# A change to a kernel

A Trainium2 kernel in raw Bass. Each change is traced through the code before it is run; then its result is given, and at the end why.

## The inputs

From the reference program:

~~~python
D_MODEL = 1024
BATCH = 1
SEQ = 512
DEPTH = 2
DEC_BATCH = 1
DEC_SEQ = 64
PAST_LEN = 512
CHUNK = 64
N_META = 16
Q_BLOCK = 128
N_EVEN = (DEPTH + 1) // 2
N_ODD = DEPTH // 2
HG_HEADS = 4
HG_DK = 128
HG_DV = 128
HG_QK = HG_HEADS * HG_DK
HG_VO = HG_HEADS * HG_DV
FOX_HEADS = 4
FOX_DH = 128
FOX_W = FOX_HEADS * FOX_DH
FOX_FORGET_INIT = 2.0
EVEN_IN = 2 * HG_QK + 2 * HG_VO + 3 * FOX_W + FOX_HEADS
EVEN_OUT = HG_VO + FOX_W
MLA_HEADS = 8
MLA_Q_LORA = 512
MLA_KV_LORA = 256
MLA_NOPE = 128
MLA_ROPE = 64
MLA_V = 128
ODD_IN = MLA_Q_LORA + MLA_KV_LORA + MLA_ROPE
ROPE_BASE = 10000.0
N_EXPERTS = 16
N_GROUPS = 4
EXPERTS_PER_GROUP = N_EXPERTS // N_GROUPS
TOP_K = 2
D_EXPERT = 256
ALPHA = (2 * DEPTH) ** 0.25
BETA = (8 * DEPTH) ** -0.25
LN_EPS = 1e-5
RMS_EPS = 1e-6
kernel_name = 'hybrid_streaming_encoder_step'
~~~

The reference program's inputs, by name, type and shape:

~~~text
x_prompt: float32 [1, 512, 1024]
x_sample: float32 [1, 64, 1024]
state_hgrn2: float32 [1, 1, 4, 128, 128]
cache_fox_k: float32 [1, 1, 512, 4, 128]
cache_fox_v: float32 [1, 1, 512, 4, 128]
cache_fox_logf: float32 [1, 1, 512, 4]
cache_mla_ckv: float32 [1, 1, 512, 256]
cache_mla_kpe: float32 [1, 1, 512, 64]
meta_tokens: float32 [16, 1024]
even_w_in: float32 [1, 1024, 3588]
hg_lb_logits: float32 [3, 512]
hg_norm_g: float32 [1, 4, 128]
fox_forget_bias: float32 [1, 4]
even_w_out: float32 [1, 1024, 1024]
mla_w_in: float32 [1, 1024, 832]
mla_q_norm_g: float32 [1, 512]
mla_kv_norm_g: float32 [1, 256]
mla_w_uq: float32 [1, 512, 1536]
mla_w_uk: float32 [1, 256, 8, 128]
mla_w_uv: float32 [1, 256, 8, 128]
mla_w_out: float32 [1, 1024, 1024]
ln_mix_g: float32 [2, 1024]
ln_mix_b: float32 [2, 1024]
ln_ffn_g: float32 [2, 1024]
ln_ffn_b: float32 [2, 1024]
router_w: float32 [1024, 16]
router_bias: float32 [16]
moe_w_gate: float32 [2, 16, 1024, 256]
moe_w_up: float32 [2, 16, 1024, 256]
moe_w_down: float32 [2, 16, 256, 1024]
~~~

## The kernel

This version passes the check below. Parts that the changes do not touch are left out, as marked.

~~~python
from contextlib import ExitStack
import numpy as np
import concourse.bass as bass
from concourse import mybir
F32 = mybir.dt.float32
BF16 = mybir.dt.bfloat16
I32 = mybir.dt.int32
ALU = mybir.AluOpType
ACT = mybir.ActivationFunctionType
AX = mybir.AxisListType.X
D = 1024
KD = D // 128
SEQ, NS, NM, PAST = 512, 64, 16, 512
TILES = [128, 128, 128, 128, NS + NM]
NT = len(TILES)
TOK = sum(TILES)
PAD = 128 * NT
META0 = SEQ + NS
HH, FH, MH = 4, 4, 8
# ... lines 20 to 26 left out
NEG = -1e30
# ... lines 28 to 33 left out
def shape_constants():
    s = np.arange(128)[:, None]
    t = np.arange(128)[None, :]
    parts = {}
# ... lines 38 to 45 left out
    for i in range(4):
        pos[i] = NM + 128 * i + np.arange(128)
    pos[4, :NS] = PAST + np.arange(NS)
    pos[4, NS:NS + NM] = np.arange(NM)
    inv = np.float32(10000.0) ** (-np.arange(32, dtype=np.float32) / np.float32(32))
    ang = pos[:, :, None] * inv.astype(np.float32)[None, None, :]
    parts["cos"] = np.cos(ang).astype(np.float32).transpose(1, 0, 2).reshape(128, NT * 32)
    parts["sin"] = np.sin(ang).astype(np.float32).transpose(1, 0, 2).reshape(128, NT * 32)
    valid = np.ones((128, NT), np.float32)
    valid[NS + NM:, 4] = 0
    parts["valid"] = valid
    parts["prio4"] = np.broadcast_to(4.0 - np.arange(4), (128, 4))
    parts["prio16"] = np.broadcast_to(16.0 - np.arange(16), (128, 16))
    parts["base"] = np.broadcast_to(128.0 * np.arange(16), (128, 16))
    s3 = s[:, :, None]
    lev = []
    for L in LEVELS:
# ... lines 63 to 71 stand in the diff
    parts["m_own_fox"] = np.where(same & (c80 <= s), 0, NEG)
    parts["m_own_mla"] = np.where(same, 0, NEG)
    parts["before"] = (s < t).astype(np.float32)
    parts["ones"] = np.ones((128, 128), np.float32)
    parts["tok"] = np.stack([np.broadcast_to(np.arange(NT), (128, NT)),
                             np.broadcast_to(s, (128, NT))], 2).reshape(128, 2 * NT)
    where, n = {}, 0
    for name, a in parts.items():
        where[name] = (n, n + a.shape[1])
        n += a.shape[1]
    blob = np.concatenate([np.ascontiguousarray(a, np.float32) for a in parts.values()], 1)
    return blob, where
class Signal:
    def __init__(self, sem, keys, step=1):
        self.sem = sem
        self.at = {k: (n + 1) * step for n, k in enumerate(keys)}
        self.total = len(self.at) * step
# ... lines 89 to 92 left out
        self.eng, self.sem, self.n = eng, sem, 0
# ... lines 94 to 103 left out
def build_step(nc, const_where, consts, a, o):
# ... lines 105 to 110 left out
    with ctx:
        def sb(name, shape, dt=F32):
            return ctx.enter_context(nc.sbuf_tensor(name, shape, dt))
        def sem(name):
            return ctx.enter_context(nc.semaphore(name))
        def signal(name, keys, step=1):
            return Signal(sem(name), keys, step)
# ... lines 118 to 121 left out
        identb = sb("identb", [128, 128], BF16)
        iotab = sb("iotab", [128, 128], BF16)
        def const(name):
            lo, hi = const_where[name]
            return cst[:, lo:hi] if lo < n_f32 else cstb[:, lo - n_f32:hi - n_f32]
        ident, reset = const("ident"), const("reset")
# ... lines 128 to 134 left out
        xr = sb("xr", [128, 2, D])
        rb = sb("rb", [128, 2, D])
        lng = sb("lng", [128, 2, D])
# ... lines 138 to 144 stand in the diff
            c = cursor[0]
            cursor[0] += n
            assert cursor[0] <= 768
            return small[:, c:c + n]
        psum = [ctx.enter_context(nc.psum_tensor(f"pair{p}", [128, 1024], F32)) for p in range(4)]
        class Region:
            def __init__(self, start=0):
                self.n = start
            def take(self, words):
                v = arena[:, self.n:self.n + words]
                self.n += words
                assert self.n <= ARENA, self.n
                return v
        r0 = Region()
        fq = r0.take(4 * TOK).rearrange("p (h t) -> p h t", h=4)
        KCOL = NM + TOK
        fkT = r0.take(4 * KCOL).rearrange("p (h t) -> p h t", h=4)
# ... lines 162 to 177 left out
        ft = rb[:, :, :].rearrange("p b n -> p (b n)")[:, 0:3 * PAD].rearrange("p (b t) -> p b t", b=3)
        hgn = xr[:, 0, 0:512]
        consts_in = arena[:, 0:n_all - n_f32]
        r1 = Region(hg_start)
        fv = r1.take(NT * 512).rearrange("p (i n) -> p i n", i=NT)
        kpT = r1.take(4 * PAST).rearrange("p (h t) -> p h t", h=4)
        vp = r1.take(4 * 512).rearrange("p (j n) -> p j n", j=4)
        fks = r1.take(2 * 512).rearrange("p (b n) -> p b n", b=2)
        kps = r1.take(4 * 512).rearrange("p (b n) -> p b n", b=4)
        nfb = r1.take(2 * 592).rearrange("p (s t) -> p s t", s=2)
        lf = r1.take(PAST + TOK)
# ... lines 189 to 204 stand in the diff
        knpT = r2.take(4 * PAST).rearrange("p (k t) -> p k t", k=4)
        r3 = Region(r2.n)
        mv_ = r2.take(9 * 512).rearrange("p (j n) -> p j n", j=9)
        assert r2.n <= ARENA - ATT
# ... lines 209 to 212 left out
        assert r3.n <= r2.n
        r3 = Region(r2.n - 4608 - 4 * PAST)
        pst = r3.take(4 * 384).rearrange("p (b n) -> p b n", b=4)
        rtmp = arena[:, ARENA - ATT:ARENA - ATT + 1024].rearrange("p (b n) -> p b n", b=4)
        qng = arena[:, ARENA - ATT + 1024:ARENA - ATT + 1024 + 768]
# ... lines 218 to 240 left out
        amax, nmax, rsum, rinv = col(3), col(3), col(3), col(3)
# ... lines 242 to 284 left out
        fox_units = [("fox", h, i) for h in range(FH) for i in range(NT)]
        mla_units = [("mla", h, i) for h in range(MH) for i in range(NT)]
        att_units = fox_units + mla_units
# ... lines 288 to 355 left out
            def sem(self, key):
                return self.of[pair_of[key]].sem
            def __getitem__(self, key):
                return self.of[pair_of[key]][key]
        pe_full = Pairs("full")
        ps_free = Pairs("free")
        before = {}
# ... lines 363 to 369 left out
        def filled(eng, key):
            eng.wait_ge(*pe_full[key])
# ... lines 372 to 416 left out
        st_hg = signal("hg_states_stored", ["all"], 32)
        fk_st = [signal(f"fox_k_stored{b}", [(i, p) for i in range(b, NT, 2)
                                             for p in range(2 if i == 4 else 1)], 16) for b in range(2)]
        fv_st = signal("fox_v_stored", ["all"], 16 * 6)
# ... lines 421 to 423 left out
        fv_sb = Written(lambda i: ("fv", i))
# ... lines 425 to 427 left out
        lf_st = signal("logf_stored", ["all"], 48)
        kp_sb = Written(lambda j: ("kp", j))
        N_ATT = len(att_units)
        mx_sb = signal("row_max_ready", list(range(N_ATT)))
        ex_fox = signal("fox_probs_written", list(range(len(fox_units))))
        class Exps:
# ... lines 434 to 440 stand in the diff
        lnk = [(s, i) for s in range(4) for i in range(NT)]
        xr_in = [signal(f"residual_loaded{i}", [(s, i, c) for s in range(4)
                                                for c in range(2 if (s == 0 and i == 4) else 1)], 16)
# ... lines 444 to 450 left out
        lng_in = signal("ln_params_loaded", list(range(4)), 32)
# ... lines 452 to 461 left out
        mi_st = [signal(f"mla_stored{b}", [(i, c) for i in range(b, NT, 2)
                                           for c in range(4 if i == 4 else 2)], 16) for b in range(2)]
        pt_sb = Written(lambda j: ("pt", j))
        qp_sb = signal("q_rope_written", list(range(NT)))
# ... lines 466 to 497 left out
        for name, c, slot, last in (("f", 1, 0, ("f", 3)), ("v", 2, 2, ("v", 4)), ("q", 0, 4, ("q", 3)),
                                    ("g", 3, 2, ("g", 4)), ("fq", 4, 2, ("fq", 3)), ("fk", 5, 0, ("fk", 4)),
                                    ("fv", 6, 4, ("fv", 4))):
# ... lines 501 to 534 left out
        down_d = a["moe_w_down"].rearrange("l e (k p) n -> (l e) p k n", p=128)
        def mixed(k, i):
            src = mixT[:, k, :] if k < 4 else xT[:, k, :]
# ... lines 538 to 543 stand in the diff
            n = NM + 128 * (i + 1)
            return (512, [(512, n)]) if n <= 512 else (512 - n // 2, [(512 - n // 2, n // 2), (512, n // 2)])
        def row_dst(i, prompt, sample):
            if i < 4:
                return [((0, 128), prompt[NM + 128 * i:NM + 128 * i + 128, :])]
            return [((0, NS), sample[:, :]), ((NS, NS + NM), prompt[0:NM, :])]
        def pairs(view, L):
            part = list(view.ap[0])
# ... lines 552 to 556 left out
        def _(sp):
            def load_item(n):
                name, slot, _, src, _, view = items[n]
                for last in earlier_users(n):
                    sp.wait_ge(*pe_full[last])
                sp.dma_start(view, src).then_inc(w_in[slot].sem, 16)
# ... lines 563 to 570 left out
            sp.dma_start(x_in[0:NS, 4, :], a["x_sample"][0]).then_inc(x_loaded[4].sem, 16)
            sp.dma_start(x_in[NS:NS + NM, 4, :], a["meta_tokens"]).then_inc(x_loaded[4].sem, 16)
            for n in range(n_items0):
                load_item(n)
            for l in range(2):
                last_att = 19 if l == 0 else N_ATT - 1
                sp.wait_ge(*oT_ps[last_att])
                if l == 0:
                    sp.wait_ge(*fv_st["all"])
                    for b in range(2):
                        sp.wait_ge(fk_st[b].sem, fk_st[b].total)
                    sp.wait_ge(*st_hg["all"])
                    sp.wait_ge(*lf_st["all"])
                else:
                    for b in range(2):
                        sp.wait_ge(mi_st[b].sem, mi_st[b].total)
                load_expert(l, 2)
                load_expert(l, 3)
                sp.wait_ge(*pe_full[("wo", l, 4)])
# ... lines 590 to 626 left out
            for s in (st_hg, fv_st, lf_st, *fk_st, *mi_st, *x_st, *y_st):
                sp.wait_ge(s.sem, s.total)
        @block.gpsimd
        def _(pool):
# ... lines 631 to 634 left out
            def inverse_root(dst, src, eps, done):
                P, n = src.shape
                chain(pool.tensor_scalar(src, src, eps, None, ALU.add))
                pool.tensor_tensor(dst, src, neg_half[0:P, 0:n], ALU.pow).then_inc(done.sem, 1)
# ... lines 639 to 644 left out
            for u, (h, i) in enumerate(units):
# ... lines 646 to 648 left out
                if u >= 2:
                    pool.wait_ge(*pe_full[("A", u - 2)])
                for n, L in enumerate(LEVELS):
                    both, mid = pairs(bn[:, h % 2, 0, 128 * i:128 * i + 128], L)
                    dst = gbuf[:, u % 2, n, :].rearrange("p (q s r) -> p q s r", s=2, r=L)
                    last = pool.tensor_tensor(dst, both, mid, ALU.subtract)
# ... lines 655 to 662 left out
            pool.wait_ge(*s_sb[19])
            pool.dma_start(st_hg_dst[0], sp_).then_inc(st_hg.sem, 16)
            pool.dma_start(st_hg_dst[1], ss_).then_inc(st_hg.sem, 16)
# ... lines 666 to 671 stand in the diff
                           allow_slow_non_contiguous=True).then_inc(past_in.sem, 16)
            def store_rows(i, tile, prompt, sample, sm):
                for (lo, hi), dst in row_dst(i, prompt, sample):
                    pool.dma_start(dst, tile[lo:hi, :]).then_inc(sm, 16)
# ... lines 676 to 680 left out
            for i in range(NT):
                pool.wait_ge(*fv_sb[i])
                store_rows(i, fv[:, i, :], v2[0], v2[1], fv_st.sem)
            pool.wait_ge(*lf_sb["x"])
            fp = flf_prompt[0, 0].rearrange("t h -> h t")
            pool.dma_start(fp[:, NM:NM + SEQ], lf[0:4, PAST:PAST + SEQ], allow_slow_non_contiguous=True).then_inc(lf_st.sem, 16)
            pool.dma_start(fp[:, 0:NM], lf[0:4, PAST + META0:PAST + TOK], allow_slow_non_contiguous=True).then_inc(lf_st.sem, 16)
            pool.dma_start(flf_sample[0, 0].rearrange("t h -> h t"), lf[0:4, PAST + SEQ:PAST + META0],
                           allow_slow_non_contiguous=True).then_inc(lf_st.sem, 16)
            def load_residual(s, i):
                b, dst, sm = i % 2, residual(s, i), xr_in[i].sem
                if s % 2 == 1 and i >= 2:
                    pool.wait_ge(*pe_full[("wo", s // 2, 4)])
# ... lines 694 to 697 left out
                if s == 0 and i < 4:
                    pool.dma_start(dst, xf[0][128 * i:128 * i + 128, :]).then_inc(sm, 16)
                elif s == 0:
                    pool.dma_start(dst[0:NS], xf[1][:, :]).then_inc(sm, 16)
                    pool.dma_start(dst[NS:NS + NM], xf[2][:, :]).then_inc(sm, 16)
                else:
                    pool.wait_ge(*x_st[b][(s - 1, i)])
                    pool.dma_start(dst[0:TILES[i]], x_rows[s - 1][128 * i:128 * i + TILES[i], :]).then_inc(sm, 16)
# ... lines 706 to 711 left out
            def layer_norm_rows(s):
# ... lines 713 to 716 left out
                for i in range(NT):
# ... lines 718 to 728 left out
                    else:
                        pool.dma_start(y_sample[0], t[0:NS, :]).then_inc(x_st[i % 2].sem, 16)
# ... lines 731 to 738 left out
            def experts(l):
# ... lines 740 to 767 left out
                pool.wait_ge(*zero_st["all"])
# ... lines 769 to 772 left out
            pool.wait_ge(*zero_st["all"])
# ... lines 774 to 783 left out
            for i in range(NT):
                P, b = TILES[i], i % 2
                pool.wait_ge(*mi_ms[i])
                inverse_root(mst[0:P, b, 2:4], mst[0:P, b, 0:2], RMS_EPS, mi_a)
# ... lines 788 to 793 stand in the diff
        @block.tensor
        def _(pe):
            def transpose_tile(s, i, src):
                P = TILES[i]
                ps = claim(pe, ("T", s, i))
                for k in range(KD):
                    last = pe.transpose(ps[:, 128 * k:128 * k + P], src[0:P, 128 * k:128 * k + 128], ident[0:P, 0:P])
                last.then_inc(pe_full.sem(("T", s, i)), 1)
            def to_tokens(key, i, w, n, chunks=KD, src=None, sl=None):
# ... lines 803 to 807 left out
                last.then_inc(pe_full.sem(key), 1)
            def to_features(key, w, src, ncol):
# ... lines 810 to 816 left out
                last.then_inc(pe_full.sem(key), 1)
            pe.wait_ge(*id_in["all"])
            for i in range(NT):
                pe.wait_ge(*x_loaded[i]["all"])
# ... lines 821 to 828 left out
            def unit_a(u):
                h, i = units[u]
                P, c0 = TILES[i], 128 * i
# ... lines 832 to 837 left out
                pe.matmul(ps[0:P, 896:896 + P], qk[:, h % 2, 0, c0:c0 + P], qk[:, h % 2, 1, c0:c0 + P],
                               start=True, stop=True).then_inc(pe_full.sem(("A", u)), 1)
            def unit_b(u):
                h, i = units[u]
                P, c0, hc = TILES[i], 128 * i, slice(128 * h, 128 * h + 128)
# ... lines 843 to 845 left out
                pe.transpose(kdT_bank[0:P, :], kd[:, h % 2, c0:c0 + P], ident).then_inc(kdT_ps.sem, 1)
# ... lines 847 to 851 left out
                if i == 4:
                    pe.wait_ge(*state_in["all"])
# ... lines 854 to 867 left out
            def unit_c(u):
# ... lines 869 to 872 left out
                pe.transpose(ogT_bank[:, 0:P], og[0:P, u % 2, :], ident[0:P, 0:P]).then_inc(ogT_ps.sem, 1)
            def fk_step(i):
                to_tokens(("fk", i), i, weights(pe, "fk"), 512)
            def project(kind, n, ks):
# ... lines 877 to 884 left out
                if KD - 1 in ks:
                    last.then_inc(pe_full.sem(key), 1)
# ... lines 887 to 889 left out
            for u in range(len(units)):
                if u == 18:
                    pe.wait_ge(vec_in.sem, vec_in.total)
# ... lines 893 to 905 left out
            for i in range(1, NT + 1):
# ... lines 907 to 912 left out
                for h in range(4):
                    last = pe.transpose(ps[:, 128 * h:128 * h + P], fks[0:P, j % 2, 128 * h:128 * h + 128], ident[0:P, 0:P])
                last.then_inc(pe_full.sem(("fkt", j)), 1)
            w = weights(pe, "fv")
            for i in range(NT):
                to_tokens(("fv", i), i, w, 512)
            pe.wait_ge(past_in.sem, 48)
            for j in range(4):
                ps = claim(pe, ("kp", j))
                for h in range(4):
                    last = pe.transpose(ps[:, 128 * h:128 * h + 128], kps[:, j, 128 * h:128 * h + 128], ident)
                last.then_inc(pe_full.sem(("kp", j)), 1)
            def att_scores(n):
                kind, h, i = att_units[n]
                nb, P, k0 = att_rows(i)
# ... lines 928 to 967 stand in the diff
                nb, P, k0 = att_rows(i)
# ... lines 969 to 981 stand in the diff
            def attention(first, last):
                for n in range(first, last + 3):
                    if n < last:
                        kind, h, i = att_units[n]
                        if kind == "fox" and i == 0:
                            for s in range(2):
                                ps = claim(pe, ("nf", h, s))
                                lo = 512 - 512 * s
                                if s == 0:
                                    pe.matmul(ps[:, 0:512], sel4[0:4, h, :], ff[0:4, 512:1024], start=True, stop=True)
                                    m = pe.matmul(ps[:, 512:592], sel4[0:4, h, :], ff[0:4, 1024:PAST + TOK], start=True, stop=True)
                                else:
                                    m = pe.matmul(ps[:, 0:512], sel4[0:4, h, :], ff[0:4, 0:512], start=True, stop=True)
                                m.then_inc(pe_full.sem(("nf", h, s)), 1)
                        att_scores(n)
                    if n - 3 >= first:
# ... lines 998 to 1008 left out
            def out_and_experts(l):
                w0, w1 = weights(pe, ("wo", l, 0)), weights(pe, ("wo", l, 1))
                lastn = 19 if l == 0 else N_ATT - 1
                pe.wait_ge(*ps_free[("PT", lastn)])
                pe.wait_ge(*ps_free[("PT", lastn - 1)])
                for i in range(NT):
# ... lines 1015 to 1022 left out
                    last.then_inc(pe_full.sem(("wo", l, i)), 1)
# ... lines 1024 to 1039 left out
                last.then_inc(pe_full.sem(("rk", l)), 1)
# ... lines 1041 to 1046 left out
            def slot_tokens(l, g):
# ... lines 1048 to 1053 left out
                last.then_inc(pe_full.sem(("ix", l, g)), 1)
            def combine(l, i):
# ... lines 1056 to 1064 left out
                last.then_inc(pe_full.sem(("cb", l, i)), 1)
# ... lines 1066 to 1068 left out
            def router_logits(l, i):
# ... lines 1070 to 1075 left out
                last.then_inc(pe_full.sem(("lg", l, i)), 1)
# ... lines 1077 to 1170 left out
            def latents_t(i):
# ... lines 1172 to 1178 left out
                pe.transpose(ps[:, 768:768 + P], kpb[0:P, i % 2, :], ident[0:P, 0:P]).then_inc(pe_full.sem(("mt", i)), 1)
            for i in range(NT):
# ... lines 1181 to 1187 left out
                last.then_inc(pe_full.sem(("mi", i)), 1)
# ... lines 1189 to 1192 left out
            for j in range(4):
# ... lines 1194 to 1196 left out
                last.then_inc(pe_full.sem(("pt", j)), 1)
            uq = weights(pe, "uq")
            def rope_t(i):
                P = TILES[i]
                pe.wait_ge(*qp_sb[i])
# ... lines 1202 to 1204 left out
                last.then_inc(pe_full.sem(("qt", i)), 1)
            for i in range(NT):
# ... lines 1207 to 1213 left out
                last.then_inc(pe_full.sem(("qp", i)), 1)
# ... lines 1215 to 1219 left out
            for g in range(2):
# ... lines 1221 to 1225 left out
                for j in range(9):
                    ps = claim(pe, ("mv", g, j))
                    P = TILES[j] if j < 5 else 128
                    src = ckT[:, :, 128 * j:128 * j + P] if j < 5 else ckpT[:, :, 128 * (j - 5):128 * (j - 5) + 128]
# ... lines 1230 to 1232 left out
                    last.then_inc(pe_full.sem(("mv", g, j)), 1)
# ... lines 1234 to 1243 left out
        def _(act):
# ... lines 1245 to 1265 left out
            act.wait_ge(*pe_full[("T", -1, 3)])
# ... lines 1267 to 1269 left out
            def q_copy(h):
                if h >= 2:
                    last = ("A", 5 * (h - 2) + 4)
                    act.wait_ge(*pe_full[last])
# ... lines 1274 to 1315 left out
            def copy_scaled(dst, key, n, scale):
                ps = filled(act, key)
                src = ps[:, 0:n] if n <= 512 else token_halves(ps)
                act.mul(dst if n <= 512 else token_halves(dst), src, scale).then_inc(ps_free.sem(key), 1)
            def fk_copy(i):
                P, key = TILES[i], ("fk", i)
                if i == 0:
                    act.wait_ge(*st_hg["all"])
                    act.wait_ge(*og_sb[19])
                    act.wait_ge(*ogT_ps[19])
                if i >= 2:
                    act.wait_ge(*pe_full[("fkt", i - 2)])
# ... lines 1328 to 1364 left out
            for i in range(1, NT + 1):
# ... lines 1366 to 1369 left out
                ps = filled(act, key)[:, 0:512].rearrange("p (h t) -> p h t", h=4)
                if j == 4:
                    copy(fkT[:, :, 0:NM], ps[:, :, NS:P])
# ... lines 1373 to 1378 stand in the diff
            act.activation(l2[0:4, :], l2[0:4, :], ACT.Ln, bias=one[0:4]).then_inc(lf_l.sem, 1)
            for j in range(4):
                key = ("kp", j)
                copy(kpT[:, :, 128 * j:128 * j + 128], filled(act, key)[:, 0:512].rearrange("p (h t) -> p h t", h=4)).then_inc(ps_free.sem(key), 1)
            def att_exp(n):
                kind, _, i = att_units[n]
# ... lines 1385 to 1393 stand in the diff
                else:
                    act.wait_ge(*pe_full[("PT", n - 3)])
                    start, _ = score_parts(i)
                    src = psum[pair_of[("S", n)]][0:P, start:start + W - k0]
                    filled(act, ("S", n))
                    act.activation(dst, src, ACT.Exp, bias=nmax[0:P, b:b + 1],
                                              accum_out=rsum[0:P, b:b + 1]).then_inc(ps_free.sem(("S", n)), 1)
            def att_pt(n):
                nb, P, _ = att_rows(att_units[n][2])
                ps = filled(act, ("PT", n))
                if n >= 2:
                    act.wait_ge(*oT_ps[n - 2])
                copy(pT[:, n % 2, 0:128 * nb].rearrange("p (j t) -> p j t", j=nb)[:, :, 0:P],
                               ps[:, 512:512 + 128 * nb].rearrange("p (j t) -> p j t", j=nb)[:, :, 0:P]).then_inc(pT_a.sem, 1)
            def attention(first, last):
                for n in range(first, last + 2):
# ... lines 1410 to 1414 left out
            def out_and_experts(l):
# ... lines 1416 to 1425 left out
                for e in range(NE + 1):
                    if e < NE:
# ... lines 1428 to 1430 left out
                        lo = 512 * (e % 2)
                        act.activation(eg[:, e % 2, :], psum[1][:, lo:lo + 256], ACT.Exp, scale=-1.0).then_inc(eg_sb.sem, 1)
# ... lines 1433 to 1455 left out
            for i in range(NT + 1):
# ... lines 1457 to 1466 left out
                if i >= 1:
                    j, P = i - 1, TILES[i - 1]
                    ps = filled(act, ("mt", j))
# ... lines 1470 to 1483 stand in the diff
                             filled(act, key)[:, 0:512].rearrange("p (k t) -> p k t", k=4)[:, :, 0:P], SC_MLA).then_inc(ps_free.sem(key), 1)
            for g in range(2):
# ... lines 1486 to 1488 left out
                for h in range(4):
                    copy_scaled(qnT[:, h, :], ("qn", g, h), TOK, SC_MLA)
                    copy(knT[:, h, 0:NM], filled(act, ("kn", g, h))[:, 512 + META0 - TOK // 2:512 + TOK // 2])
                    copy_scaled(knT[:, h, NM:KCOL], ("kn", g, h), TOK, 1.0)
                    copy_scaled(knpT[:, h, :], ("knp", g, h), PAST, 1.0)
                if g == 0:
                    for b in range(2):
                        act.wait_ge(mi_st[b].sem, mi_st[b].total)
# ... lines 1497 to 1502 stand in the diff
        @block.vector
        def _(dve):
            chain = Chain(dve, c_dve)
            tt, ts, stt, copy = dve.tensor_tensor, dve.tensor_scalar, dve.scalar_tensor_tensor, dve.tensor_copy
            def bc(v, n):
                return v.unsqueeze(len(v.shape)).to_broadcast(list(v.shape) + [n])
# ... lines 1509 to 1518 left out
            dve.wait_ge(*lbl_in["all"])
# ... lines 1520 to 1532 left out
            def f_steps(h):
# ... lines 1534 to 1539 left out
                if h >= 2:
                    last = ("A", 5 * (h - 2) + 4)
                    dve.wait_ge(*pe_full[last])
                chain(tt(qk[:, b, 0, 0:TOK], f2, f1, ALU.mult))
                ts(f0, f1, omlb[:, h:h + 1], lb[:, h:h + 1], ALU.mult, ALU.add).then_inc(f_sig.sem, 1)
# ... lines 1545 to 1575 left out
            def unit_b(u):
# ... lines 1577 to 1579 left out
                if i == 4:
                    dve.wait_ge(*state_in["all"])
# ... lines 1582 to 1593 left out
            dve.wait_ge(*cst_in["all"])
# ... lines 1595 to 1600 left out
            dve.wait_ge(vec_in.sem, vec_in.total)
            for i in range(NT):
                gate(i)
            for u in range(20):
# ... lines 1605 to 1612 left out
                if u == 19:
                    dve.wait_ge(*zero_st["all"])
                    ps = filled(dve, ("lf", 0))
                    ts(token_halves(l1[0:4, :]), token_halves(ps[0:4, :]), fb4[0:4, :], None, ALU.add).then_inc(ps_free.sem(("lf", 0)), 1)
# ... lines 1617 to 1622 left out
            dve.wait_ge(*st_hg["all"])
# ... lines 1624 to 1637 left out
            scan_of(own + SEQ, own + META0, ff[0:4, PAST - 1:PAST]).then_inc(lf_sb.sem, 1)
            def att_max(n):
                kind, h, i = att_units[n]
                nb, P, k0 = att_rows(i)
                W, b = 80 + 128 * nb, n % 3
                if kind == "fox" and i == 0:
                    own_key, past_key = ("nf", h, 0), ("nf", h, 1)
                    ps = filled(dve, own_key)
                    copy(nfb[:, 0, 80:592], ps[:, 0:512])
                    copy(nfb[:, 0, 0:80], ps[:, 512:592])
                    copy(nfb[:, 1, 0:80], ps[:, 512:592]).then_inc(ps_free.sem(own_key), 1)
                    ps = filled(dve, past_key)
                    copy(nfb[:, 1, 80:592], ps[:, 0:512]).then_inc(ps_free.sem(past_key), 1)
# ... lines 1651 to 1654 left out
                src = filled(dve, key)[0:P, start:start + W - k0]
                if n >= 3:
                    dve.wait_ge(*ex_sb[n - 3])
# ... lines 1658 to 1682 stand in the diff
                dve.wait_ge(*oT_ps[n])
                dst = mixed((4 if kind == "fox" else 0) + h, i)
                copy(dst, psum[pair_of[("PT", n)]][:, 256:256 + P]).then_inc(ps_free.sem(("PT", n)), 1)
            def attention(first, last):
                for n in range(first, last + 3):
                    if n < last:
                        att_max(n)
                    if n - 3 >= first:
                        att_out(n - 3)
                    if first <= n - 2 < last:
# ... lines 1693 to 1698 stand in the diff
                r, src = rb[0:P, b, :], rb[0:P, b, :]
                if (s, i) > (0, 1):
                    ps_, pi = (s, i - 2) if i >= 2 else (s - 1, 4 if b == 0 else 3)
                    dve.wait_ge(*x_st[b][(ps_, pi)])
                    if ps_ < 3:
                        dve.wait_ge(*pe_full[("T", ps_, pi)])
# ... lines 1705 to 1709 left out
                else:
                    key = ("cb", l, i)
                    src = filled(dve, key)[0:P, :]
                st = lst[0:P, b, :]
                dve.bn_stats(st[:, 0:6], src[:, 0:512])
                chain(dve.bn_stats(st[:, 6:12], src[:, 512:1024]))
# ... lines 1716 to 1726 left out
            R = [rtile(n) for n in range(10)]
            f80 = lambda v: v.rearrange("p i e -> p (i e)")
            over_i = lambda v: v.unsqueeze(1).to_broadcast([128, NT, v.shape[1]])
            def router(l):
                n20 = lambda v: v.rearrange("p i (g j) -> p (i g) j", j=4)
                S = [f80(r)[:, 0:20] for r in R]
# ... lines 1733 to 1813 left out
            def experts(l):
# ... lines 1815 to 1819 left out
                def hidden(e):
                    b, lo = e % 2, 512 * (e % 2)
# ... lines 1822 to 1902 left out
            def logits_copy(l, i):
                key = ("lg", l, i)
                P = TILES[i]
# ... lines 1906 to 1911 stand in the diff
                ps = filled(dve, key)
                if i == 0:
                    dve.wait_ge(mg_in.sem, 32)
# ... lines 1915 to 1917 left out
                if i >= 2:
                    dve.wait_ge(*pe_full[("mt", i - 2)])
                    dve.wait_ge(mi_st[b].sem, 32 * (i // 2))
# ... lines 1921 to 1928 left out
                for lo in (0, 64):
                    tt(kpb[0:P, b, lo:lo + 32], rt(P, 0)[:, 0:32], rt(P, 1)[:, 0:32], ALU.subtract)
                    last = tt(kpb[0:P, b, lo + 32:lo + 64], rt(P, 2)[:, 0:32], rt(P, 3)[:, 0:32], ALU.add)
                last.then_inc(mi_sb.sem, 1)
            dve.wait_ge(*mi_sb[NT - 1])
            for i in range(NT):
# ... lines 1935 to 1937 left out
                cs, sn = (t[0:P, i, :].unsqueeze(1).to_broadcast([P, MH, 32]) for t in (cos, sin))
                if i >= 1:
                    dve.wait_ge(*qp_sb[i - 1])
                if i >= 2:
                    dve.wait_ge(*pe_full[("qt", i - 2)])
                tt(v(0), ps[:, :, 0, :], cs, ALU.mult)
                tt(v(1), ps[:, :, 1, :], sn, ALU.mult)
                tt(v(2), ps[:, :, 0, :], sn, ALU.mult)
                tt(v(3), ps[:, :, 1, :], cs, ALU.mult).then_inc(ps_free.sem(key), 1)
                dve.wait_ge(*ps_free[key])
# ... lines 1948 to 1953 stand in the diff
_INS = ['x_prompt', 'x_sample', 'state_hgrn2', 'cache_fox_k', 'cache_fox_v', 'cache_fox_logf', 'cache_mla_ckv',
        'cache_mla_kpe', 'meta_tokens', 'even_w_in', 'hg_lb_logits', 'hg_norm_g', 'fox_forget_bias', 'even_w_out',
        'mla_w_in', 'mla_q_norm_g', 'mla_kv_norm_g', 'mla_w_uq', 'mla_w_uk', 'mla_w_uv', 'mla_w_out', 'ln_mix_g',
        'ln_mix_b', 'ln_ffn_g', 'ln_ffn_b', 'router_w', 'router_bias', 'moe_w_gate', 'moe_w_up', 'moe_w_down']
_L = NM + SEQ
_OUTS = [(1, SEQ, D), (1, NS, D), (1, 1, HH, DH, DH), (1, 1, _L, FH, DH), (1, 1, _L, FH, DH), (1, 1, _L, FH),
         (1, 1, _L, KVL), (1, 1, _L, ROPE), (1, 1, HH, DH, DH), (1, 1, NS, FH, DH), (1, 1, NS, FH, DH),
         (1, 1, NS, FH), (1, 1, NS, KVL), (1, 1, NS, ROPE)]
def kernel(**inputs):
# ... lines 1963 to 1965 left out
    blob, where = shape_constants()
    arrays, args = {"shape_constants": blob}, {}
    consts = nc.dram_tensor("shape_constants", blob.shape, F32, kind="ExternalInput").ap()
# ... lines 1969 to 1976 left out
~~~

## The check

Each version is built for the chip and then run in the instruction-level simulator with its race detector on. The run must end, and the outputs must be finite and agree with the reference within bounds. A version can fail by a data race, a semaphore race, a deadlock, NaN or inf, wrong values, a read of memory that it has not written, or a refusal by the build. The simulator fills memory that was never written with NaN and refuses most reads of bytes that still belong to an earlier tile.

## Change 1, to the kernel above

~~~diff
--- before.py
+++ after.py
@@ -63,9 +63,8 @@
         lev.append((s // (2 * L) == t // (2 * L)) & (s % (2 * L) < L) & (t % (2 * L) >= L))
     lev.append(s == t)
     parts["lev"] = np.stack(lev, 1).reshape(128, 8 * 128).astype(np.float32)
-    unmasked = np.zeros((128, NM + 384))
-    parts["m_causal"] = np.concatenate([unmasked, np.where(t <= s, 0, NEG)], 1)
-    parts["m_group"] = np.concatenate([unmasked, np.where((s < 64) & (t >= 64), NEG, 0)], 1)
+    parts["m_causal"] = np.where(t <= s, 0, NEG)
+    parts["m_group"] = np.broadcast_to(np.where(s < 64, NEG, 0), (128, 64))
     c80 = np.arange(80)[None, :]
     parts["m_past"] = np.broadcast_to(np.where(s < NS, 0, NEG), (128, PAST))
     same = (s < NS) == (c80 < NS)
@@ -138,7 +137,7 @@
         rw = sb("rw", [128, KD, NE])
         small = sb("small", [128, 768])
         ints = sb("ints", [128, 64], I32)
-        ARENA = 22528
+        ARENA = 23808
         arena = sb("arena", [128, ARENA])
         cursor = [0]
         def col(n):
@@ -189,16 +188,17 @@
         ff = r1.take(PAST + TOK)
         l1, l2 = xr[:, 1, 0:TOK], r1.take(TOK)
         sel4 = r1.take(4 * 128).rearrange("p (h t) -> p h t", h=4)
-        ATT = 2 * 592 + 2 * 128 + 2 * 640
+        ATT = 2 * 592 + 2 * 640
         r1.n = max(r1.n, ARENA - ATT)
         probs = [r1.take(592), r1.take(592), rb[:, 0, 0:592]]
-        diag = [r1.take(128), r1.take(128), rb[:, 1, 0:128]]
+        probs_own = rb[:, 1, 0:592]
         pT = r1.take(2 * 640).rearrange("p (b t) -> p b t", b=2)
         r2 = Region()
         cqT = r2.take(4 * TOK).rearrange("p (k t) -> p k t", k=4)
         ckT = r2.take(2 * TOK).rearrange("p (k t) -> p k t", k=2)
         ckpT = r2.take(2 * PAST).rearrange("p (k t) -> p k t", k=2)
-        peT, pepT = r2.take(KCOL), r2.take(PAST)
+        peT = r2.take(2 * KCOL).rearrange("p (v t) -> p v t", v=2)
+        pepT = r2.take(2 * PAST).rearrange("p (v t) -> p v t", v=2)
         qpT = r2.take(4 * TOK).rearrange("p (k t) -> p k t", k=4)
         qnT = r2.take(4 * TOK).rearrange("p (k t) -> p k t", k=4)
         knT = r2.take(4 * KCOL).rearrange("p (k t) -> p k t", k=4)
@@ -434,7 +434,10 @@
             def __getitem__(self, n):
                 return ex_fox[n] if att_units[n][0] == "fox" else ps_free[("S", n)]
         ex_sb = Exps()
-        dg_sb = signal("row_scale_written", list(range(N_ATT)))
+        sc_sb = signal("probs_scaled", list(range(N_ATT)))
+        pz_sb = signal("prompt_probs_padded", [0, 1])
+        vz_sb = signal("last_value_rows_zeroed", ["fox", "mla"])
+        pez_sb = signal("rope_keys_padded", ["all"])
         pT_a = signal("pT_blocks_written", list(range(N_ATT)))
         pT_b = signal("pT_own_written", list(range(N_ATT)))
         oT_ps = signal("oT_in_psum", list(range(N_ATT)))
@@ -538,6 +541,11 @@
             return src[:, 128 * i:128 * i + TILES[i]]
         def att_rows(i):
             return (4 if i == 4 else i + 1), TILES[i], (0 if i == 4 else NS)
+        def probs_of(n):
+            i = att_units[n][2]
+            return probs_own if i == 4 else probs[(4 * (n // NT) + i) % 3]
+        def own_rows(i):
+            return TILES[4] if i == 4 else 128
         def score_parts(i):
             if i == 4:
                 return 432, [(432, 80), (512, PAST)]
@@ -666,6 +674,7 @@
             pool.wait_ge(st_hg.sem, 32)
             pool.wait_ge(*og_sb[19])
             pool.wait_ge(*ogT_ps[19])
+            pool.memset(fv[64:128, 4, :], 0.0).then_inc(vz_sb.sem, 1)
             pool.dma_start(vp, a["cache_fox_v"][0, 0].rearrange("(j p) h d -> p j (h d)", p=128)).then_inc(past_in.sem, 16)
             pool.dma_start(kps, a["cache_fox_k"][0, 0].rearrange("(j p) h d -> p j (h d)", p=128)).then_inc(past_in.sem, 16)
             pool.dma_start(lf[0:4, 0:PAST], a["cache_fox_logf"][0, 0].rearrange("t h -> h t"),
@@ -788,6 +797,10 @@
                 pool.wait_ge(*mi_sb[i])
                 store_rows(i, cvb[:, i % 2, :], ckv_prompt[0, 0], ckv_sample[0, 0], mi_st[i % 2].sem)
                 store_rows(i, kpb[:, i % 2, 0:ROPE], kpe_prompt[0, 0], kpe_sample[0, 0], mi_st[i % 2].sem)
+            for b in range(2):
+                pool.wait_ge(mi_st[b].sem, mi_st[b].total)
+            pool.wait_ge(*pe_full[("qt", 4)])
+            pool.memset(mv_[64:128, 4, :], 0.0).then_inc(vz_sb.sem, 1)
             layer_norm_rows(2)
             experts(1)
             layer_norm_rows(3)
@@ -928,40 +941,42 @@
                 W, c0 = 128 * nb, 128 * i
                 ps = claim(pe, ("S", n))
                 start, parts = score_parts(i)
-                hh, r = h % 4, slice(64 * (h % 2), 64 * (h % 2) + 64)
+                hh = h % 4
                 if kind == "fox":
                     lq, keys, past = [fq[:, h, c0:c0 + P]], [fkT[:, h, :]], [kpT[:, h, :]]
                     m_own, m_diag = const("m_own_fox"), const("m_causal")
                 else:
-                    lq = [qnT[:, hh, c0:c0 + P], qpT[r, h // 2, c0:c0 + P]]
-                    keys, past = [knT[:, hh, :], peT[r, :]], [knpT[:, hh, :], pepT[r, :]]
+                    lq = [qnT[:, hh, c0:c0 + P], qpT[:, h // 2, c0:c0 + P]]
+                    keys, past = [knT[:, hh, :], peT[:, h % 2, :]], [knpT[:, hh, :], pepT[:, h % 2, :]]
                     m_own, m_diag = const("m_own_mla"), const("m_group")
                 done = 0
                 for lo, cols in parts:
                     if i < 4:
                         ks = [k_[:, done:done + cols] for k_ in keys]
-                        first = NM + 512 - (NM + W) + done
-                        mask = m_diag[:, first:first + cols]
+                        mask = m_diag if done + cols == NM + W else None
                     elif done == 0:
                         ks, mask = [k_[:, NM + 512:NM + TOK] for k_ in keys], m_own
                     else:
                         ks, mask = past, const("m_past")
                     for c, (q_, k_) in enumerate(zip(lq, ks)):
-                        pe.matmul(ps[0:P, lo:lo + cols], q_, k_, start=(c == 0), stop=False)
-                    last = pe.matmul(ps[0:P, lo:lo + cols], identb[0:P, 0:P], mask[0:P, :], start=False, stop=True)
+                        last = pe.matmul(ps[0:P, lo:lo + cols], q_, k_, start=(c == 0),
+                                         stop=(mask is None and c == len(lq) - 1))
                     done += cols
+                    if mask is not None:
+                        m = mask.shape[1]
+                        last = pe.matmul(ps[0:P, lo + cols - m:lo + cols], identb[0:P, 0:P], mask[0:P, :],
+                                         start=False, stop=True)
                 last.then_inc(pe_full.sem(("S", n)), 1)
             def att_transpose(n):
                 _, _, i = att_units[n]
                 nb, P, k0 = att_rows(i)
-                pe.wait_ge(*ex_sb[n])
-                pe.wait_ge(*dg_sb[n])
+                pe.wait_ge(*sc_sb[n])
                 ps = claim(pe, ("PT", n))
-                d = diag[n % 3][0:P, 0:P]
-                pe.matmul(ps[k0:80, 0:P], probs[n % 3][0:P, k0:80], d, start=True, stop=True)
+                src, eye, R = probs_of(n), ident[0:P, 0:P], own_rows(i)
+                pe.transpose(ps[0:R, 0:P], src[0:P, 0:R], eye)
                 for j in range(nb):
-                    last = pe.matmul(ps[:, 512 + 128 * j:512 + 128 * j + P],
-                                     probs[n % 3][0:P, 80 + 128 * j:208 + 128 * j], d, start=True, stop=True)
+                    last = pe.transpose(ps[:, 512 + 128 * j:512 + 128 * j + P],
+                                        src[0:P, 80 + 128 * j:208 + 128 * j], eye)
                 last.then_inc(pe_full.sem(("PT", n)), 1)
             def att_values(n):
                 kind, h, i = att_units[n]
@@ -969,13 +984,14 @@
                 pe.wait_ge(*pT_a[n])
                 pe.wait_ge(*pT_b[n])
                 out = psum[pair_of[("PT", n)]][:, 256:256 + P]
+                R = own_rows(i)
                 if kind == "fox":
                     hc = slice(128 * h, 128 * h + 128)
-                    vo, vb = fv[k0:80, 4, hc], [(vp if i == 4 else fv)[:, j, hc] for j in range(nb)]
+                    vo, vb = fv[0:R, 4, hc], [(vp if i == 4 else fv)[:, j, hc] for j in range(nb)]
                 else:
                     hc = slice(128 * (h % 4), 128 * (h % 4) + 128)
-                    vo, vb = mv_[k0:80, 4, hc], [mv_[:, (5 + j) if i == 4 else j, hc] for j in range(nb)]
-                pe.matmul(out, vo, pT[k0:80, n % 2, 512:512 + P], start=True, stop=False)
+                    vo, vb = mv_[0:R, 4, hc], [mv_[:, (5 + j) if i == 4 else j, hc] for j in range(nb)]
+                pe.matmul(out, vo, pT[0:R, n % 2, 512:512 + P], start=True, stop=False)
                 for j in range(nb):
                     last = pe.matmul(out, vb[j], pT[:, n % 2, 128 * j:128 * j + P], start=False, stop=(j == nb - 1))
                 last.then_inc(oT_ps.sem, 1)
@@ -1373,6 +1389,8 @@
                 copy(fkT[:, :, NM + 128 * j:NM + 128 * j + P], ps[:, :, 0:P]).then_inc(ps_free.sem(key), 1)
             for i in range(NT):
                 P, key = TILES[i], ("fv", i)
+                if i == 4:
+                    act.wait_ge(*vz_sb["fox"])
                 copy(fv[0:P, i, :], filled(act, key)[0:P, 0:512]).then_inc(ps_free.sem(key), 1)
             act.wait_ge(*lf_x["x"])
             chain(act.activation(l2[0:4, :], l2[0:4, :], ACT.Exp, scale=-1.0))
@@ -1385,9 +1403,11 @@
                 nb, P, k0 = att_rows(i)
                 W, b = 80 + 128 * nb, n % 3
                 act.wait_ge(*mx_sb[n])
-                dst = probs[b][0:P, k0:W]
+                dst = probs_of(n)[0:P, k0:W]
                 if n >= 3:
-                    act.wait_ge(*dg_sb[n - 3])
+                    act.wait_ge(*sc_sb[n - 3])
+                if n % NT == 0 and n < NT or n == len(fox_units):
+                    act.wait_ge(*pz_sb[0 if n == 0 else 1])
                 if kind == "fox":
                     act.activation(dst, dst, ACT.Exp, bias=nmax[0:P, b:b + 1],
                                               accum_out=rsum[0:P, b:b + 1]).then_inc(ex_fox.sem, 1)
@@ -1470,14 +1490,20 @@
                     cs = slice(128 * j, 128 * j + P)
                     copy(cqT[:, :, cs], ps[:, 0:512].rearrange("p (k t) -> p k t", k=4)[:, :, 0:P])
                     copy(ckT[:, :, cs], ps[:, 512:768].rearrange("p (k t) -> p k t", k=2)[:, :, 0:P])
-                    if j == 4:
-                        copy(peT[:, 0:NM], ps[:, 768 + NS:768 + P])
-                    copy(peT[:, NM + 128 * j:NM + 128 * j + P], ps[:, 768:768 + P]).then_inc(ps_free.sem(("mt", j)), 1)
+                    if j == 0:
+                        act.wait_ge(*pez_sb["all"])
+                    for v in range(2):
+                        half = slice(64 * v, 64 * v + 64)
+                        if j == 4:
+                            copy(peT[half, v, 0:NM], ps[half, 768 + NS:768 + P])
+                        last = copy(peT[half, v, NM + 128 * j:NM + 128 * j + P], ps[half, 768:768 + P])
+                    last.then_inc(ps_free.sem(("mt", j)), 1)
             for j in range(4):
                 ps = filled(act, ("pt", j))
                 cs = slice(128 * j, 128 * j + 128)
                 copy(ckpT[:, :, cs], ps[:, 0:256].rearrange("p (k t) -> p k t", k=2))
-                copy(pepT[:, cs], ps[:, 256:384]).then_inc(ps_free.sem(("pt", j)), 1)
+                copy(pepT[0:64, 0, cs], ps[0:64, 256:384])
+                copy(pepT[64:128, 1, cs], ps[64:128, 256:384]).then_inc(ps_free.sem(("pt", j)), 1)
             for j in range(NT):
                 P, key = TILES[j], ("qt", j)
                 act.mul(qpT[:, :, 128 * j:128 * j + P],
@@ -1497,6 +1523,8 @@
                     act.wait_ge(*pe_full[("qt", 4)])
                 for j in range(9):
                     P, key = (TILES[j] if j < 5 else 128), ("mv", g, j)
+                    if j == 4:
+                        act.wait_ge(*vz_sb["mla"])
                     copy(mv_[0:P, j, :], filled(act, key)[0:P, 0:512]).then_inc(ps_free.sem(key), 1)
                 attention(20 + 20 * g, 40 + 20 * g)
             out_and_experts(1)
@@ -1658,25 +1686,25 @@
                 if kind == "fox":
                     if n >= 3:
                         dve.wait_ge(*pe_full[("PT", n - 3)])
-                    dve.tensor_tensor_reduce(probs[b][0:P, k0:W], src, nfb[0:P, int(i == 4), k0:W], 1.0, -3e38,
+                    dve.tensor_tensor_reduce(probs_of(n)[0:P, k0:W], src, nfb[0:P, int(i == 4), k0:W], 1.0, -3e38,
                                                   ALU.add, ALU.max, amax[0:P, b:b + 1]).then_inc(ps_free.sem(key), 1)
                     dve.wait_ge(*ps_free[key])
                     ts(nmax[0:P, b:b + 1], amax[0:P, b:b + 1], -1.0, None, ALU.mult).then_inc(mx_sb.sem, 1)
                 else:
                     dve.tensor_reduce(nmax[0:P, b:b + 1], src, AX, ALU.max, negate=True).then_inc(mx_sb.sem, 1)
             def att_scale(n):
-                P, b = TILES[att_units[n][2]], n % 3
+                nb, P, k0 = att_rows(att_units[n][2])
+                b, rows = n % 3, probs_of(n)[0:P, k0:80 + 128 * nb]
                 dve.wait_ge(*ex_sb[n])
-                if n >= 3:
-                    dve.wait_ge(*pe_full[("PT", n - 3)])
                 chain(dve.reciprocal(rinv[0:P, b:b + 1], rsum[0:P, b:b + 1]))
-                ts(diag[b][0:P, 0:P], ident[0:P, 0:P], rinv[0:P, b:b + 1], None, ALU.mult).then_inc(dg_sb.sem, 1)
+                ts(rows, rows, rinv[0:P, b:b + 1], None, ALU.mult).then_inc(sc_sb.sem, 1)
             def att_own(n):
                 _, P, k0 = att_rows(att_units[n][2])
                 ps = filled(dve, ("PT", n))
                 if n >= 2:
                     dve.wait_ge(*oT_ps[n - 2])
-                copy(pT[k0:80, n % 2, 512:512 + P], ps[k0:80, 0:P]).then_inc(pT_b.sem, 1)
+                R = own_rows(att_units[n][2])
+                copy(pT[0:R, n % 2, 512:512 + P], ps[0:R, 0:P]).then_inc(pT_b.sem, 1)
             def att_out(n):
                 kind, h, i = att_units[n]
                 P = TILES[i]
@@ -1693,6 +1721,11 @@
                         att_own(n - 2)
                     if first <= n - 1 < last:
                         att_scale(n - 1)
+            def pad_probs():
+                for buf in probs[1:]:
+                    dve.memset(buf[:, 0:64], 0.0)
+                dve.memset(probs[0][:, 0:64], 0.0).then_inc(pz_sb.sem, 1)
+            pad_probs()
             attention(0, 20)
             def layer_norm_tile(s, i):
                 l, P, b = s // 2, TILES[i], i % 2
@@ -1906,6 +1939,10 @@
                 copy(lg[0:P, i, :], filled(dve, key)[0:P, 0:NE]).then_inc(ps_free.sem(key), 1)
                 dve.wait_ge(*ps_free[key])
             out_and_experts(0)
+            dve.memset(peT[64:128, 0, :], 0.0)
+            dve.memset(peT[0:64, 1, :], 0.0)
+            dve.memset(pepT[64:128, 0, :], 0.0)
+            dve.memset(pepT[0:64, 1, :], 0.0).then_inc(pez_sb.sem, 1)
             rt = lambda P, n: rtmp[0:P, n, :]
             for i in range(NT):
                 P, b, key = TILES[i], i % 2, ("mi", i)
@@ -1948,6 +1985,7 @@
                 out = qpb[0:P, b, :].rearrange("p (h s d) -> p h s d", h=MH, s=2)
                 tt(out[:, :, 0, :], v(0), v(1), ALU.subtract)
                 tt(out[:, :, 1, :], v(2), v(3), ALU.add).then_inc(qp_sb.sem, 1)
+            pad_probs()
             attention(20, 40)
             attention(40, 60)
             out_and_experts(1)
~~~

### Trace

1. Hunks in order.
- Constants: `m_causal` shrinks to 128 columns and `m_group` to 64.
- `ARENA` goes from 22528 to 23808.
- `ATT` drops its diag part. `probs_own = rb[:, 1, 0:592]` is new. `peT` and `pepT` get two planes each.
- Signals: `dg_sb` is replaced by `sc_sb`; `pz_sb`, `vz_sb` and `pez_sb` are added.
- Helpers `probs_of` and `own_rows` are added.
- Pool memsets rows 64:128 of `fv[:,4]` and `mv_[:,4]`.
- PE: scores use full-height rope operands and a narrow mask. Probabilities are transposed with `ident`. Values use R own rows.
- ACT: waits on `vz_sb`, `sc_sb`, `pz_sb` and `pez_sb`, with half-plane rope copies.
- DVE: `att_scale` scales the rows in place, `att_own` copies R rows, `pad_probs()` runs twice, and four rope-plane memsets are added.

2. Space. `ATT` = 1184 + 1280 = 2464, so `ARENA - ATT` = 21344. r2 = 2368 + 1184 + 1024 + 1216 + 1024 + 2368 + 2368 + 2432 + 2048 + 4608 = 20640, and the assert holds. r1 takes 592 + 592 + 1280 = 2464 from 21344 and ends at 23808 exactly. The arena grows 5120 B per partition. The bf16 masks lose 400 + 464 columns (1728 B) if they lie in `cstb`. The other tensors are left out, so no full total can be formed.

3. Masks. For i=3, NM+W = 528 and the parts are (248,264) and (512,264). Only the second satisfies `done + cols == NM + W`, and its last 128 columns get the causal mask. For i=0 there is one part, (512,144), with the mask on columns 528:656. The old group mask was NEG only for s<64 and t>=64, which is exactly the last 64 columns. For i=4 the masks are 80 and 512 wide, the full parts. Does the narrow mask add correctly? The first matmul has `start=True` over all the columns, so their bits are set and the mask accumulates. Columns outside it never see `stop=True`; the Trainium skill says last_mm has no observable effect. The values are right.

4. Rope planes. For h odd, the old slice was rows 64:128; plane 1 now holds rows 64:128 with zeros in rows 0:64. Head parity and `h // 2` agree. Columns 0:16 come from j=4 and 16:608 from j=0..4, so each live half is filled. ACT waits `pez_sb` at j=0, before any `peT` or `pepT` write. Does the memset hit earlier arena users? DVE has passed the last `cb` result of layer 0, which follows the expert matmuls on PE; other users are in left-out lines.

5. Probability buffers. Units 0,1,2,3,4,5,6 use 0,1,2,0,own,1,2. A prompt buffer returns after 3 or 4 units and the own buffer after 5. `dve.wait_ge(*pe_full[("PT", n - 3)])` in fox and the matching ACT wait in MLA cover both. The removed PT wait in `att_scale` guarded diag, which is gone. `sc_sb[n]` follows `ex_sb[n]`, so PE dropping its direct exp wait loses nothing. `rinv[b]` reuse is ordered because ACT waits `sc_sb[n-3]` before exp n, and DVE waits on exp n.

6. Own block. For i=0, source columns 0:128 are zeros (0:64), meta (64:80) and the first 48 prompt columns (80:128). The value rows are sample, meta and zero, so only meta contributes. For i=4, R=80. PSUM columns 0:128 stay clear of the output at 256; `pT` rewriting waits `oT_ps[n - 2]`. Transposes are fp32 in and out, with a square identity of size P. Legal and right.

7. Value padding. Pool writes `fv[64:128,4]` after `st_hg`, `og_sb[19]` and `ogT_ps[19]`; ACT waits count 1 before copying rows 0:80. The `mv_` memset follows the `mi_st` totals and `qt` 4, the same events ACT waits for; ACT needs count 2. In group 1 the zero rows 80:128 persist. Pool needs nothing from attention first, so there is no cycle.

8. First `pad_probs()`. It writes columns 0:64, while prompt units write from k0=64. `pz_sb` reaches 1 for n=0. DVE has waited on `st_hg`, which follows state 19, so the old `ft` and hg users are behind it.

9. Second `pad_probs()`, before `attention(20, 40)`. What lies under the three buffers? `rtmp` starts at `ARENA - ATT` = 21344, with four planes of 256 words. `probs[0]` also starts at 21344, so its memset covers words 0:64 of plane 0. `probs[1]` starts at offset 592, so its memset covers 592:656, inside plane 2 (512:768). The rope loop uses `v(0)` to `v(3)`; their definition is left out, but the rope loop before uses `rt` on `rtmp`, and v very likely names the same four planes.

10. The last trip, i=4, ends with `tt(out[:, :, 1, :], v(2), v(3), ALU.add).then_inc(qp_sb.sem, 1)`. The next DVE instruction is `dve.memset(buf[:, 0:64], 0.0)` on `probs[1]`, writing plane 2 while that add may still be reading it. Does a wait stand between? `pad_probs` has none, and nobody on DVE waits `qp_sb[4]` there. Inside the loop the same reuse is guarded by `dve.wait_ge(*qp_sb[i - 1])`, and the crossing from the previous loop by `dve.wait_ge(*mi_sb[NT - 1])`. Before this change, DVE wrote none of these words next: MLA `att_max` writes only `nmax`, and ACT wrote the probabilities after `mx_sb`. The Trainium skill's Vector page warns that the DRAIN is a start gap and no visibility fence, and that an unheld next operation starts earlier; it measures this for reads after writes, not writes after reads. So the pair is unordered by any semaphore, though an in-order pipe may make it harmless.

11. `probs[2]` is `rb[:, 0]`, which also holds layer-norm output. The memset has no `x_st` wait. Stores of stage 1 may be ordered through Pool's `mi_a`, but those lines are left out, so this stays undecided.

12. Weighing. Arithmetic, shapes, semaphore counts and buffer rotation hold. The leading fault is the second `pad_probs()` writing the `rtmp` planes directly behind their last reader with no wait, where every neighbouring reuse has one. If the race detector counts same-engine write-after-read, it is met on every schedule. If it accepts queue order, the version likely passes. The forecast leans narrowly to a data race.

Verdict before the run: it fails with a data race (chance of passing: 45 in 100).

### Result

The version failed with a data race.

~~~text
RaceCondition: Single-core race (core 0)
WRITE(arena) without proper synchronization with prior op READ(arena) which is DVE instruction #883, but this WRITE is only synchronized with DVE instructions through #881.
Prior Instruction I-8870 : DVE TensorTensor out=[dt.float32@arena_set+17856:[[23808, 80], [64, 8], [1, 32]]] in=[dt.float32@arena_set+21856:[[23808, 80], [1, 256]], dt.float32@arena_set+22112:[[23808, 80], [1, 256]]] op=AluOpType.add  update:S[q_rope_written]++1
Current Instruction I-8871 : DVE Memset out=[dt.float32@arena_set+21936:[[23808, 128], [1, 64]]] mode=Const constant=0 
  F
~~~

## Trying a fix

Step 10 found it. I-8870 is trip 4's add: it reads 21856 (`v(2)`) and 22112 (`v(3)`). I-8871 zeroes 64 words of `probs[1]` at 21936. `qp_sb[NT - 1]` supplies the missing order. `x_st[0][(1, 4)]` settles step 11's undecided `rb` store.

~~~diff
--- before.py
+++ after.py
@@ -1986,4 +1986,6 @@
                 tt(out[:, :, 0, :], v(0), v(1), ALU.subtract)
                 tt(out[:, :, 1, :], v(2), v(3), ALU.add).then_inc(qp_sb.sem, 1)
+            dve.wait_ge(*qp_sb[NT - 1])
+            dve.wait_ge(*x_st[0][(1, 4)])
             pad_probs()
             attention(20, 40)
~~~

The count for trip 4 comes from the add that reads planes 2 and 3, and it follows the subtract that reads plane 0, so all arena memsets become ordered. The store wait is the one `layer_norm_tile(2, 0)` already makes; the store it counts needs only DVE work ahead of it, so no cycle is expected. No space or count changes. The MLA half of the change has not yet been shown to run clean, which is the main risk. Chance of passing: 79 in 100.

The patched version passed the check.

The run confirms that the waits order the second `pad_probs()` in the simulator; the patched version was not run on a chip. The `qp_sb` wait cures the reported pair. The `x_st` wait answers no message and was not tested alone, so its need, which rests on left-out lines, is unproven. It may be more order than needed: DVE's padding can no longer overlap that store. No part of the change is given up.

## Why change 1 failed

Before the change, DVE did not write these words next. ACT's exp did, after `act.wait_ge(*mx_sb[n])`, and the two old `diag` buffers in the arena began at 20992, beyond the end of `rtmp` at 20832.

Whether a chip would be harmed is unclear: the Trainium skill's PSUM page calls the VectorE queue strict FIFO.

The trace in hindsight. The forecast was right, and steps 9 and 10 decided it. Step 9 rested on the left-out definition of `v`, which the message's operands bear out. Step 12 left open whether the detector counts a same-engine write after read, and the result settles that it does. Step 11's doubt about `probs[2]` in `rb` rests on left-out lines. The first result does not mention it, and the patched version waits for that store, so its pass does not show whether the order was already there.

To carry over. When a change adds a write to a region that earlier code used as scratch, compute the word ranges and look for a wait or an explicit drain that orders the write after the last reader's completion, directly or through something ordered after it, even if reader and writer share one engine, because this detector does not accept queue order between two VectorE instructions.
